# A change to a kernel

A Trainium2 kernel in raw Bass for eight cores. Each change is traced through the code before it is run; then its result is given, and at the end why.

## The inputs

From the reference program:

~~~python
D_MODEL = 1024
BATCH = 16
SEQ = 2048
DEPTH = 1
DEC_BATCH = 32
DEC_SEQ = 32
PAST_LEN = 2048
CHUNK = 64
D_LRU = D_MODEL
N_LRU_HEADS = 16
LRU_BLOCK = D_LRU // N_LRU_HEADS
LRU_C = 8.0
CONV_W = 4
POOL_WINDOWS = (2, 4, 8, 16)
N_POOL_GROUPS = len(POOL_WINDOWS)
D_POOL = D_MODEL // 2
POOL_GROUP = D_POOL // N_POOL_GROUPS
POOL_OUT_GROUP = D_MODEL // N_POOL_GROUPS
POOL_STATE = max(POOL_WINDOWS) - 1
D_PLE = 256
EPS = 1e-6
SPLITS = (D_LRU, 2 * D_LRU, 2 * D_LRU + D_POOL, 2 * D_LRU + D_POOL + D_MODEL,
          2 * D_LRU + D_POOL + 2 * D_MODEL)
IN_COLS = 2 * D_LRU + D_POOL + 3 * D_MODEL
kernel_name = "hybrid_rglru_pool_streaming_step"
def setup_inputs(seed: int = 0) -> dict:
    key = jax.random.key(seed)
    ks = jax.random.split(key, 32)
    f32 = jnp.float32
    nrm = lambda k, shape, s: jax.random.normal(k, shape, f32) * s
    a0 = jax.random.uniform(ks[13], (DEPTH, D_LRU), f32, 0.9, 0.999)
    s = a0 ** (1.0 / LRU_C)
    lru_lambda = jnp.log(s) - jnp.log1p(-s)
    return {
        "x_prompt": nrm(ks[0], (BATCH, SEQ, D_MODEL), 1.0),
        "x_sample": nrm(ks[1], (DEC_BATCH, DEC_SEQ, D_MODEL), 1.0),
        "p_prompt": nrm(ks[2], (DEPTH, BATCH, SEQ, D_PLE), 1.0),
        "p_sample": nrm(ks[3], (DEPTH, DEC_BATCH, DEC_SEQ, D_PLE), 1.0),
        "state_conv": nrm(ks[4], (DEPTH, DEC_BATCH, CONV_W - 1, D_LRU), 1.0),
        "state_lru": nrm(ks[5], (DEPTH, DEC_BATCH, D_LRU), 0.5),
        "state_pool": nrm(ks[6], (DEPTH, DEC_BATCH, POOL_STATE, D_POOL), 1.0),
        "norm_mix": 1.0 + nrm(ks[7], (DEPTH, D_MODEL), 0.05),
        "w_in": nrm(ks[8], (DEPTH, D_MODEL, IN_COLS), D_MODEL ** -0.5),
        "conv_w": nrm(ks[9], (DEPTH, CONV_W, D_LRU), CONV_W ** -0.5),
        "conv_b": nrm(ks[10], (DEPTH, D_LRU), 0.02),
        "w_rg_a": nrm(ks[11], (DEPTH, N_LRU_HEADS, LRU_BLOCK, LRU_BLOCK), LRU_BLOCK ** -0.5),
        "b_rg_a": nrm(ks[12], (DEPTH, D_LRU), 0.02),
        "w_rg_i": nrm(ks[14], (DEPTH, N_LRU_HEADS, LRU_BLOCK, LRU_BLOCK), LRU_BLOCK ** -0.5),
        "b_rg_i": nrm(ks[15], (DEPTH, D_LRU), 0.02),
        "lru_lambda": lru_lambda,
        "w_pool": nrm(ks[16], (DEPTH, N_POOL_GROUPS, POOL_GROUP, POOL_OUT_GROUP), POOL_GROUP ** -0.5),
        "b_pool": nrm(ks[17], (DEPTH, N_POOL_GROUPS, POOL_OUT_GROUP), 0.02),
        "pool_scale": 1.0 + nrm(ks[18], (DEPTH, D_MODEL), 0.1),
        "w_out": nrm(ks[19], (DEPTH, D_MODEL, D_MODEL), D_MODEL ** -0.5),
        "norm_ple": 1.0 + nrm(ks[20], (DEPTH, D_MODEL), 0.05),
        "w_ple_gate": nrm(ks[21], (DEPTH, D_MODEL, D_MODEL), D_MODEL ** -0.5),
        "w_ple": nrm(ks[22], (DEPTH, D_PLE, D_MODEL), D_PLE ** -0.5),
        "final_norm": 1.0 + nrm(ks[23], (D_MODEL,), 0.05),
    }
~~~

## The kernel

This version passes the check below. Parts that the changes do not touch are left out, as marked.

~~~python
import numpy as np
from contextlib import ExitStack
import concourse.bass as bass
import concourse.mybir as mybir
from concourse.bass_utils import run_bass_kernel_spmd
F32 = mybir.dt.float32
BF16 = mybir.dt.bfloat16
AF = mybir.ActivationFunctionType
ALU = mybir.AluOpType
NCORES = 8
EPS = 1e-6
D = 1024
IN_COLS = 5632
NM = IN_COLS // 128
RING_N = 10
NSTAGE = 6
LOOK = 7
SAMPLE = 8
G2, CW, CB, BA, BI, LAM, BP, PSC = 8, 16, 48, 56, 64, 72, 80, 88
HBA, HBI, CL, HCL, BPS = 0, 8, 16, 24, 32
EVEN = dict(halo=-0.5618, xl=0.0, copy=0.0597, save=0.5928, gl=0.1655, conv=0.1166, ml=0.2069, tgl=0.2685,
            tml=0.4572, sml=0.6266, gates=1.2168, tri=1.33, exp=2.321, ti=1.5711, min=2.3304, sqrt=2.5586,
# ... lines 23 to 25 left out
ODD = dict(halo=-0.2559, xl=0.0, copy=0.0412, save=1.1518, gl=0.0998, conv=0.2148, ml=0.2853, tgl=0.1658,
# ... lines 27 to 30 left out
OUT = dict(pb=0.68, o=0.5518, cadd=0.6414, cast=0.8392, csq=1.0673, crs=1.3206, t=1.273, pgm=2.29, th=2.4607,
           f=2.4914, gate=2.5127, res=2.52, ysq=3.0178, yrs=3.1065, fin=3.4123, store=3.7054)
L_STEPS = (("halo", "pool"), ("xl", "pe"), ("copy", "act"), ("save", "pool"), ("gl", "pe"), ("conv", "dve"),
           ("ml", "pe"), ("tgl", "act"), ("tml", "act"), ("sml", "dve"), ("xcb", "act"), ("gates", "pe"),
           ("tri", "act"), ("exp", "act"), ("ti", "dve"), ("min", "dve"), ("a2", "act"), ("sqrt", "act"),
           ("scan", "dve"), ("out", "pool"))
Q1_STEPS = (("xphalo", "pool"), ("xp", "pe"), ("xpcopy", "act"), ("win", "dve"), ("psave", "pool"), ("pl", "dve"))
Q2_STEPS = (("gp", "pe"), ("mp", "pe"), ("tgp", "act"), ("pg", "pe"), ("tmp", "act"), ("smp", "dve"),
            ("spg", "dve"), ("add", "pool"))
ENGINES = ("pe", "act", "dve", "pool", "sp")
TWO_BANKS = ("gates", "o", "pgm", "f", "wp", "sc")
EMPTIES = {("act", "copy"): ("xl",), ("act", "tgl"): ("gl",), ("act", "tml"): ("ml",), ("act", "tri"): ("gates",),
           ("act", "xpcopy"): ("xp",), ("act", "tgp"): ("gp",), ("act", "tmp"): ("mp",), ("dve", "spg"): ("pg",),
           ("dve", "cadd"): ("o",), ("act", "th"): ("pgm",), ("dve", "gate"): ("f",), ("act", "acp"): ("atr",),
           ("act", "stcp"): ("st",), ("dve", "cv"): ("cv",), ("dve", "wp"): ("wp",), ("dve", "sc"): ("sc",)}
W_COL = dict(xl=0, gl=8, ml=28, xp=16, gp=20, mp=36)
def ntiles(S):
    return 1 if S == SAMPLE else 4
A_TILES = [(S, j) for S in range(9) for j in range(ntiles(S))]
A_ORDER = list(range(16)) + [32] + list(range(16, 32))
NAT = len(A_TILES)
def base(S):
    return 20 + 8 * (S - 2)
def l_slot(S, c):
    if S == SAMPLE:
        return base(3 + c // 2) + c
    return 2 * c + S if S < 2 else base(S) + c
def q1_slot(S, g):
    if S == SAMPLE:
        return base(3 + g) + 2 * g + 1
    return 4 * g + S if S < 2 else base(S) + 2 * g + 1
def q2_slot(S, c):
    if S == SAMPLE:
        return base(3 + c // 2) + c + 2
    return 2 * c + 2 + S if S < 2 else base(S) + c + 2
def host(S, c, per=2):
    return 3 + c // per if S == SAMPLE else 0 if S < 2 else S
def plan():
    ev = []
    def at(tau, eng, step, it=0):
        ev.append((tau, len(ev), eng, step, it))
    for S in range(9):
        late = 0.003 if S == SAMPLE else 0.0
        for c in range(8):
            t = l_slot(S, c)
            F = ODD if t % 2 else EVEN
            for step, eng in L_STEPS:
                at(t + F[step] + late, eng, step, (S, c))
            t = q2_slot(S, c)
            F = ODD if t % 2 else EVEN
            for step, eng in Q2_STEPS:
                at(t + F[step] + late, eng, step, (S, c))
        for g in range(4):
            t = q1_slot(S, g)
            F = ODD if t % 2 else EVEN
            for step, eng in Q1_STEPS:
                at(t + F["win" if step == "psave" else step] + late, eng, step, (S, g))
    def a_tile(k, t2, sq, sc):
        i = A_ORDER.index(k)
        at(sq, "act", "asq", k)
# ... lines 91 to 109 left out
    for S in range(3, 8):
        for j, d in enumerate((-6, -4, -2, -1)):
            t2 = base(S) + d
            F = ODD if t2 % 2 else EVEN
# ... lines 114 to 125 left out
        for step, eng in (("pb", "pool"), ("o", "pe"), ("cadd", "dve"), ("cast", "dve"), ("csq", "act"), ("crs", "dve"),
                          ("t", "sp"), ("pgm", "pe"), ("th", "act"), ("f", "pe"), ("gate", "dve"),
                          ("res", "dve" if pi >= 29 else "pool"), ("ysq", "act"), ("yrs", "dve"), ("fin", "dve"),
                          ("store", "sp")):
# ... lines 130 to 134 left out
    for S, t in ((3, base(3) + 10.45), (7, base(7) + 12.0773), (SAMPLE, base(6) + 11.31)):
# ... lines 136 to 160 left out
    for tau, _, eng, step, it in ev:
        if step in W_COL:
# ... lines 163 to 171 left out
    def load(tau):
        nonlocal n_load, seq
        if n_load < NM and n_load < n + NSTAGE:
            at2.append((tau, 10 ** 6 + seq, "sp", "wload", n_load))
            n_load += 1
            seq += 1
# ... lines 178 to 206 left out
        _, _, eng, step, it = what
# ... lines 208 to 219 left out
    order = {e: [] for e in ENGINES}
# ... lines 221 to 226 left out
    for tau, _, eng, step, it in ev:
# ... lines 228 to 236 left out
    return order, fetch, index, last, [k for k, _ in c_order], banks
def c_buf(pi):
    return ("x", pi - 29) if 29 <= pi < 32 else ("r", pi % 3)
def build_program(stop=None):
    nc = bass.Bass("TRN2", target_bir_lowering=False)
    es = ExitStack()
    def din(name, shape, dt=F32):
        return nc.dram_tensor(name, shape, dt, kind="ExternalInput").ap()
    def dout(name, shape):
        return nc.dram_tensor(name, shape, F32, kind="ExternalOutput").ap()
# ... lines 247 to 278 left out
    d_wsc = nc.dram_tensor("win_bf16", [NM, 128, 1024], BF16, kind="Internal").ap()
    def sb(name, shape, dt=F32):
        return es.enter_context(nc.sbuf_tensor(name, shape, dt))[:]
    WOUT = sb("wout", [128, 8 * 1024], BF16)
    WPG = sb("wpg", [128, 8 * 1024], BF16)
    WPE = sb("wpe", [128, 2 * 1024], BF16)
    WA = sb("wa", [128, 8 * 128], BF16)
    WI = sb("wi", [128, 8 * 128], BF16)
    WPOOL = sb("wpool", [128, 4 * 256], BF16)
    G3 = sb("g3bc", [128, 1024])
    G1BC = sb("g1bc", [128, 1024])
    IDF = sb("identf", [128, 128])
    IDB = sb("identb", [128, 128], BF16)
    CV = sb("cvec", [128, 96])
    CV2 = sb("cvec2", [128, 40])
    INVC = sb("invc", [128, 4 * 16])
    NEGH = sb("negh", [128, 1])
    SC16 = sb("sc16", [128, 8 * 16])
    SP60 = sb("sp60", [128, 4 * 60])
    CONVH = [sb("convh%d" % c, [128, 3]) for c in range(8)]
    HST = [sb("hst%d" % c, [128, 1]) for c in range(8)]
    POOLH = [sb("poolh%d" % g, [128, 15]) for g in range(4)]
    STP = sb("stgp", [128, 92])
    STS = sb("stgs", [128, 4 * 92])
    XS = [sb("xs%d" % i, [128, 1024]) for i in range(3)]
    XRT = sb("xrt", [128, 4 * 1024])
    XR = [XRT[:, i * 1024:(i + 1) * 1024] for i in range(3)]
    TGC = XRT[:, 3072:4096]
    UB = [sb("ub%d" % i, [128, 1024], BF16) for i in range(2)]
    U2 = [sb("u2_%d" % i, [128, 1024], BF16) for i in range(2)]
    JUNK = sb("junk", [128, 1024], BF16)
    UT = [sb("ut%d" % i, [128, 8 * 512], BF16) for i in range(2)]
    MG = [sb("mg%d" % i, [128, 8 * 512], BF16) for i in range(2)]
    UTS = sb("uts", [128, 8 * 128], BF16)
    MGS = sb("mgs", [128, 8 * 128], BF16)
    RING = [sb("wr%d" % i, [128, 1024], BF16) for i in range(RING_N)]
    WKT = sb("wk", [128, 14 * 512])
    WKTS = sb("wks", [128, 12 * 128])
    XLW = [sb("xlw%d" % i, [128, 515]) for i in range(2)]
    XPW = sb("xpw", [128, 16 + 527])
    XLWS = sb("xlws", [128, 4 * 35])
    XPWS = sb("xpws", [128, 4 * 63])
    SA = sb("sa", [128, 543])
    SAS = sb("sas", [128, 4 * 63])
    XCB = [sb("xcb%d" % i, [128, 512], BF16) for i in range(2)]
    XCBS = [sb("xcbs%d" % i, [128, 128], BF16) for i in range(2)]
    PL = [sb("pl%d" % i, [128, 512], BF16) for i in range(2)]
    PLS = sb("pls", [128, 128], BF16)
    T16 = sb("t16", [128, 16])
    STA = [sb("sta%d" % i, [128, 4]) for i in range(5)]
    STC = [sb("stc%d" % i, [128, 4]) for i in range(5)]
    U2T = [sb("u2t%d" % i, [128, 8 * 128], BF16) for i in range(2)]
    P32 = [sb("p32_%d" % i, [128, 256]) for i in range(2)]
    PB = [sb("pb%d" % i, [128, 256], BF16) for i in range(2)]
    PT = [sb("pt%d" % i, [128, 256], BF16) for i in range(2)]
    ps_t = es.enter_context(nc.psum_tensor("psum", [128, 8 * 512], F32))
    PS = [ps_t[:, i * 512:(i + 1) * 512] for i in range(8)]
# ... lines 336 to 342 left out
    sc16_v = SC16.rearrange("p (c n) -> p c n", c=8)
    sp60_v = SP60.rearrange("p (g n) -> p g n", g=4)
    wpgf = WPG.bitcast(F32)
    WPGST = [wpgf[:, h * 1024:(h + 1) * 1024] for h in range(4)]
    WST = [WPGST[0], WPGST[1], XR[0], WPGST[2], WPGST[3], XR[1]]
    UST = [XR[2], TGC]
    mg0f = MG[0].bitcast(F32)
    MG0ST = [mg0f[:, h * 1024:(h + 1) * 1024] for h in range(2)]
    def ring(t, width, first, n):
        return [t[:, (first + i) * width:(first + i + 1) * width] for i in range(n)]
    ACC, TR, TI, AA, TM, TG = (ring(WKT, 512, f, n) for f, n in ((0, 2), (2, 2), (4, 2), (6, 2), (10, 3), (13, 1)))
    TG2, TM2 = (ring(WKT, 512, f, 1) for f in (8, 9))
    ACCS, TRS, TIS, AAS, TMS, TGS = (ring(WKTS, 128, f, n)
# ... lines 356 to 359 left out
    VS = TM[1]
    S1 = WKTS[:, 0:1024]
    S2 = UTS.bitcast(F32)
    order, fetch, index, last_use, c_tiles, banks = plan()
    rank = {}
    for eng in ENGINES:
        n = {}
        for step, it in order[eng]:
            n[step] = n.get(step, 0) + 1
            rank[step, it] = n[step]
    def R(step, *it):
        return rank[step, it if len(it) > 1 else it[0]]
    l_list = sorted(((S, c) for S in range(8) for c in range(8)), key=lambda v: l_slot(*v))
    q1_list = sorted(((S, g) for S in range(8) for g in range(4)), key=lambda v: q1_slot(*v))
    q2_list = sorted(((S, c) for S in range(8) for c in range(8)), key=lambda v: q2_slot(*v))
    def back(items, it, n):
        items = [(SAMPLE, i) for i in range(8)] if it[0] == SAMPLE else items
        i = items.index(it) - n
        return items[i] if i >= 0 else None
    def turn(items, it, n):
        return (it[1] if it[0] == SAMPLE else items.index(it)) % n
    names = ("warm g1row ones idf idb spread g1bc vs0 wgz negh xpz "
             "asq ars apow asc atr acp "
             "halo xl copy acc0 save gl conv ml tgl tml sml xcb gates tri exp ti min a2 sqrt mul scan hst out "
             "xphalo xp xpcopy win psave pl gp mp tgp pg tmp smp spg add "
             "pb o cadd cast csq crs cpow pgm th f gate resp resd ysq yrs ypow fin "
             "st stcp stst cv cvd cve cvf iota cvg inv wg wpmm wp scmm sc "
             "vecs wgld wpld scld g3 woutld wpeld wpg wcast_act wcast_dve").split()
    s = {n: es.enter_context(nc.semaphore(n)) for n in names}
    def slots(name, n):
        return [es.enter_context(nc.semaphore("%s%d" % (name, i))) for i in range(n)]
# ... lines 391 to 401 left out
    def xbuf(i):
        return XS[i] if i < 3 else MG0ST[i - 3] if i < 5 else (XR[2], TGC, X7)[i - 5] if i < 8 else XS[(i - 8) % 3]
    def xin(i):
        return (s_x[i], 16) if i < 8 else (s_x[(i - 8) % 3], 16 * (2 + (i - 8) // 3))
    def cbuf(pi):
        kind, b = c_buf(pi)
        return (XR if kind == "r" else XS)[b], (b if kind == "r" else 3 + b)
    c_load, y_store, n_cl = {}, {}, {}
    for step, it in order["sp"]:
        if step == "cload":
            b = cbuf(it)[1]
            n_cl[b] = n_cl.get(b, 0) + 1
            c_load[it] = y_store[it] = 16 * n_cl[b]
    def emptied(step, it, hf):
        if step == "xl":
            return s["acc0"], rank["copy", it]
        if step in ("gates", "o", "pgm", "f"):
            reader = dict(gates="tri", o="cadd", pgm="th", f="gate")[step]
            return s[reader], 2 * rank[reader, it] - 1 + hf
        if step in ("spread", "wp", "sc"):
            return s["g1bc" if step == "spread" else step], hf + 1
        reader = dict(atr="acp", gl="tgl", ml="tml", xp="xpcopy", gp="tgp", mp="tmp", pg="spg", st="stcp", cv="cv")[step]
        return s[reader], rank[reader, it]
    def bank(step, it, hf=0):
        return PS[banks[step, it, hf][0]]
    saved_at = {}
    n_save = [0] * RING_N
    for step, it in order["sp"]:
# ... lines 430 to 432 left out
    def chunk(step, it):
        n = index[host(it[0], it[1], 1 if step == "xp" else 2), W_COL[step] + it[1]]
        if n < NM:
            return n, s["wcast_act" if n % 2 else "wcast_dve"], n // 2 + 1
        r = n % RING_N
        return n, s_ring[r], 16 * ((n - r) // RING_N + 1 - (NM - 1 - r) // RING_N - 1)
    first_user = {}
    for step, it in order["pe"]:
        if step in W_COL:
            first_user.setdefault(chunk(step, it)[0], (step, it))
    def shape(S):
        return (4, 32, 128) if S == SAMPLE else (1, 512, 512)
    def seg(ap, S):
        return ap.rearrange("p (s l) -> p s l", s=shape(S)[0])
    def ut_of(S):
        return (UTS if S == SAMPLE else UT[S % 2]).rearrange("p (k n) -> p k n", k=8)
    def mg_of(S):
        return (MGS if S == SAMPLE else MG[S % 2]).rearrange("p (k n) -> p k n", k=8)
    def xlw_of(it):
        t = XLWS if it[0] == SAMPLE else XLW[l_slot(*it) % 2]
        return t.rearrange("p (s w) -> p s w", s=shape(it[0])[0])
    def xpw_of(S):
        t = XPWS if S == SAMPLE else XPW
        return t, t.rearrange("p (s w) -> p s w", s=shape(S)[0])[:, :, 16:]
    def sa_of(S):
        t = SAS if S == SAMPLE else SA
        return t, t.rearrange("p (s w) -> p s w", s=shape(S)[0])[:, :, 16:]
    def pl_of(it):
        return PLS if it[0] == SAMPLE else PL[turn(q1_list, it, 2)]
    def work(prompt, sample, items, it):
        t = sample if it[0] == SAMPLE else prompt
        return t[turn(items, it, len(t))][:, 0:shape(it[0])[2]]
    def acc_of(it):
        return work(ACC, ACCS, l_list, it)
    def tr_of(it):
        return work(TR, TRS, l_list, it)
    def ti_of(it):
        return work(TI, TIS, l_list, it)
    def aa_of(it):
        return work(AA, AAS, l_list, it)
    def tm_of(it):
        return work(TM, TMS, l_list, it)
    def tg_of(it):
        return work(TG, TGS, l_list, it)
    def xcb_of(it):
        return work(XCB, XCBS, l_list, it)
    def x_src(k):
        S, j = A_TILES[k]
        r = S * 512 + j * 128
        return d_xs[:, :] if S == SAMPLE else d_xp[r:r + 128, :]
    def p_src(k):
        S, j = A_TILES[k]
        r = S * 512 + j * 128
        return d_ps[:, :] if S == SAMPLE else d_pp[r:r + 128, :]
    def y_dst(k):
        S, j = A_TILES[k]
        r = S * 512 + j * 128
        return o_ys[:, :] if S == SAMPLE else o_yp[r:r + 128, :]
    def tg_tail(pi):
        return pi >= 29 and pi % 2 == 1
    def tgc_of(pi):
        return MG0ST[0] if tg_tail(pi) else TGC
    def res_done(pi):
        return (s["resd"], R("res", pi) - R("res", 29) + 1) if pi >= 29 else (s["resp"], R("res", pi))
    def firsts(S):
        return S in (0, 4)
    def lasts(S):
        return S in (3, 7, SAMPLE)
    def pe_program(pe):
        def take(step, it, hf=0):
            b, before = banks[step, it, hf]
            if before:
                pe.wait_ge(*emptied(*before))
            return PS[b]
        def project(step, it):
            S, c = it
            N = shape(S)[2]
            n, sem, val = chunk(step, it)
            b = take(step, it)
            ut_v = ut_of(S)
            wv = RING[n % RING_N].rearrange("p (k n) -> p k n", k=8)
            if first_user[n] == (step, it):
                pe.wait_ge(sem, val)
            for kc in range(8):
                mm = pe.matmul(b[:, 0:N], lhsT=wv[:, kc, :], rhs=ut_v[:, kc, :], start=(kc == 0), stop=(kc == 7))
            mm.then_inc(s[step], 1)
# ... lines 519 to 523 left out
        for step, it in order["pe"]:
# ... lines 525 to 544 left out
            elif step == "gates":
                S, c = it
                N = shape(S)[2]
# ... lines 548 to 553 left out
            elif step == "pg":
                S, c = it
                N = shape(S)[2]
# ... lines 557 to 589 left out
                    mm.then_inc(s["f"], 1)
            elif step == "st":
                S = it
                nseg = shape(S)[0]
                ST = STS if S == SAMPLE else STP
                pe.wait_ge(s["hst"], R("out", S, 7))
                pe.wait_ge(s["save"], R("save", S, 7))
                pe.wait_ge(s["psave"], R("psave", S, 3))
                b = take(step, it)
                for g in range(nseg):
                    mm = pe.transpose(out=b[0:92, g * 128:(g + 1) * 128], in_=ST[:, g * 92:(g + 1) * 92], identity=IDF)
                mm.then_inc(s["st"], 1)
            elif step == "cv":
                pe.wait_ge(s["idf"], 2)
# ... lines 604 to 623 left out
    def act_program(act):
        act.wait_ge(s["negh"], 1)
        act.activation(out=JUNK[:, 0:1], in_=NEGH, func=AF.Square).then_inc(s["warm"], 1)
        junk = s["warm"], 1
        for step, it in order["act"]:
# ... lines 629 to 637 left out
            elif step == "acp":
                S, j = A_TILES[it]
                act.wait_ge(s["atr"], R("atr", it))
                act.activation(out=ut_of(S)[:, :, j * 128:(j + 1) * 128],
                               in_=bank("atr", it).bitcast(BF16).rearrange("p (k n) -> p k n", k=8),
                               func=AF.Copy).then_inc(s["acp"], 1)
            elif step == "wcast":
                n = it
                act.wait_ge(s_wst[n % NSTAGE], 16 * (n // NSTAGE + 1))
                if n >= RING_N:
                    st, who = last_use[fetch[n - RING_N]]
                    act.wait_ge(s[st], rank[st, who])
                    act.wait_ge(s_save[n % RING_N], saved_at[n - RING_N])
                act.activation(out=RING[n % RING_N], in_=WST[n % NSTAGE], func=AF.Copy).then_inc(s["wcast_act"], 1)
            elif step == "copy":
                S, c = it
                nseg, L, N = shape(S)
                b = bank("xl", it)
                act.wait_ge(s["xl"], R("xl", S, c))
                if back(l_list, it, 2 if S != SAMPLE else 1):
                    was = back(l_list, it, 2 if S != SAMPLE else 1)
                    act.wait_ge(s["conv"], 3 * R("conv", *was))
                    act.wait_ge(s["save"], R("save", *was))
                act.activation(out=xlw_of(it)[:, :, 3:3 + L], in_=seg(b[:, 0:N], S), func=AF.Copy).then_inc(s["copy"], 1)
                if back(l_list, it, 2):
                    act.wait_ge(s["ti"], R("ti", *back(l_list, it, 2)))
                elif S == SAMPLE:
                    act.wait_ge(s["sc"], 2)
                else:
                    act.wait_ge(s["wg"], 2)
                act.wait_ge(s["cv"], 1)
                act.activation(out=acc_of(it), in_=b[:, 0:N], func=AF.Identity,
                               scale=CV[:, CW + 24 + c:CW + 25 + c],
                               bias=CV[:, CB + c:CB + c + 1]).then_inc(s["acc0"], 1)
            elif step == "xcb":
                act.wait_ge(s["conv"], 3 * R("conv", *it))
                if back(l_list, it, 2):
                    act.wait_ge(s["gates"], 2 * R("gates", *back(l_list, it, 2)))
                act.activation(out=xcb_of(it), in_=acc_of(it), func=AF.Copy).then_inc(s["xcb"], 1)
            elif step == "tgl":
                S, c = it
                act.wait_ge(s["gl"], R("gl", S, c))
                if back(l_list, it, 1):
                    act.wait_ge(s["sml"], R("sml", *back(l_list, it, 1)))
                if S == SAMPLE and c >= 3:
                    act.wait_ge(s["add"], R("add", S, c - 3))
                act.activation(out=tg_of(it), in_=bank("gl", it)[:, 0:shape(S)[2]], func=AF.Silu).then_inc(s["tgl"], 1)
            elif step == "tml":
                S, c = it
                act.wait_ge(s["ml"], R("ml", S, c))
                if back(l_list, it, 2 if S == SAMPLE else 3):
                    act.wait_ge(s["out"], R("out", *back(l_list, it, 2 if S == SAMPLE else 3)))
                elif S != SAMPLE:
                    act.wait_ge(s["cv"], 1)
                act.activation(out=tm_of(it), in_=bank("ml", it)[:, 0:shape(S)[2]], func=AF.Tanh,
                               scale=0.5).then_inc(s["tml"], 1)
            elif step == "tri":
                S, c = it
                N = shape(S)[2]
                act.wait_ge(s["gates"], 2 * R("gates", S, c) - 1)
                if back(l_list, it, 2):
                    act.wait_ge(s["mul"], R("scan", *back(l_list, it, 2)))
                    act.wait_ge(s["out"], R("out", *back(l_list, it, 2)))
                act.activation(out=tr_of(it), in_=bank("gates", it, 0)[:, 0:N], func=AF.Tanh, scale=0.5,
                               bias=CV2[:, HBA + c:HBA + c + 1]).then_inc(s["tri"], 1)
                act.wait_ge(s["gates"], 2 * R("gates", S, c))
                act.activation(out=ti_of(it), in_=bank("gates", it, 1)[:, 0:N], func=AF.Tanh, scale=0.5,
                               bias=CV2[:, HBI + c:HBI + c + 1]).then_inc(s["tri"], 1)
# ... lines 706 to 784 left out
            elif step == "stcp":
                S = it
                act.wait_ge(s["st"], R("st", S))
                act.wait_ge(s["pl"], R("pl", *{3: (4, 0), 7: (7, 3), SAMPLE: (7, 0)}[S]))
                if R("stcp", S) > 1:
                    act.wait_ge(s["stst"], 16 * states[S])
                n = shape(S)[0] * 128
                act.activation(out=SA[0:92, 0:n], in_=bank("st", S)[0:92, 0:n], func=AF.Copy).then_inc(s["stcp"], 1)
    n_scan = {}
    for step, it in order["dve"]:
        if step == "scan":
            n_scan[it] = (n_scan[last_scan] if n_scan else 0) + shape(it[0])[0]
            last_scan = it
    def scans(S, c):
        return n_scan[S, c]
    states, n = {}, 0
    for step, it in order["sp"]:
        if step == "stst":
            states[it] = n
            n += 3 * shape(it)[0]
    n_states = n
    def dve_program(dve):
        def rstd(st, eps):
            return dve.tensor_scalar(out=st[:, 2:3], in0=st[:, 0:1], scalar1=1.0 / D, scalar2=eps, op0=ALU.mult,
                                     op1=ALU.add)
        dve.wait_ge(s["idf"], 2)
        dve.tensor_copy(out=IDB, in_=IDF).then_inc(s["idb"], 1)
        for hf in range(2):
            dve.wait_ge(s["spread"], hf + 1)
            dve.tensor_copy(out=G1BC[:, hf * 512:(hf + 1) * 512], in_=bank("spread", 0, hf)).then_inc(s["g1bc"], 1)
        for step, it in order["dve"]:
            if step == "ars":
# ... lines 817 to 819 left out
            elif step == "asc":
# ... lines 821 to 827 left out
                dve.scalar_tensor_tensor(out=UB[i % 2], in0=xbuf(i), scalar=STA[i % 5][:, 1:2], in1=G1BC,
                                         op0=ALU.mult, op1=ALU.mult).then_inc(s["asc"], 1)
            elif step == "wcast":
                n = it
                dve.wait_ge(s_wst[n % NSTAGE], 16 * (n // NSTAGE + 1))
                if n >= RING_N:
                    st, who = last_use[fetch[n - RING_N]]
                    dve.wait_ge(s[st], rank[st, who])
                    dve.wait_ge(s_save[n % RING_N], saved_at[n - RING_N])
                dve.tensor_copy(out=RING[n % RING_N], in_=WST[n % NSTAGE]).then_inc(s["wcast_dve"], 1)
            elif step == "conv":
                S, c = it
                nseg, L, N = shape(S)
                xlw_v = xlw_of(it)
                acc_v = seg(acc_of(it), S)
                dve.wait_ge(s["halo"], R("halo", S, c))
                dve.wait_ge(s["acc0"], R("copy", S, c))
                for j in (1, 2, 3):
                    k = 3 - j
                    if j > 1:
                        dve.wait_ge(s["conv"], 3 * R("conv", S, c) - 4 + j)
                    dve.scalar_tensor_tensor(out=acc_v, in0=xlw_v[:, :, 3 - j:3 - j + L],
                                             scalar=CV[:, CW + k * 8 + c:CW + k * 8 + c + 1], in1=acc_v,
                                             op0=ALU.mult, op1=ALU.add).then_inc(s["conv"], 1)
            elif step == "sml":
                dve.wait_ge(s["tgl"], R("tgl", *it))
                dve.wait_ge(s["tml"], R("tml", *it))
                dve.scalar_tensor_tensor(out=tm_of(it), in0=tm_of(it), scalar=1.0, in1=tg_of(it), op0=ALU.add,
                                         op1=ALU.mult).then_inc(s["sml"], 1)
            elif step == "ti":
                dve.wait_ge(s["tri"], 2 * R("tri", *it))
                dve.wait_ge(s["xcb"], R("xcb", *it))
                dve.scalar_tensor_tensor(out=ti_of(it), in0=ti_of(it), scalar=1.0, in1=acc_of(it), op0=ALU.add,
                                         op1=ALU.mult).then_inc(s["ti"], 1)
            elif step == "min":
                dve.wait_ge(s["exp"], R("exp", *it))
                dve.tensor_scalar(out=aa_of(it), in0=aa_of(it), scalar1=1.0 - 2.0 ** -24, scalar2=None,
                                  op0=ALU.min).then_inc(s["min"], 1)
            elif step == "scan":
                S, c = it
                nseg, L, N = shape(S)
                ti, a2, aa = ti_of(it), tr_of(it), aa_of(it)
                dve.wait_ge(s["sqrt"], R("sqrt", S, c))
                dve.wait_ge(s["ti"], R("ti", S, c))
                if firsts(S):
                    dve.memset(a2[:, 0:1], 0.5).then_inc(s["inv"], 1)
                    dve.wait_ge(s["inv"], 6 + len([v for v in order["dve"][:order["dve"].index((step, it)) + 1]
                                                   if v[0] == "scan" and firsts(v[1][0])]))
                dve.tensor_tensor(out=ti, in0=ti, in1=a2, op=ALU.mult).then_inc(s["mul"], 1)
                dve.wait_ge(s["mul"], R("scan", S, c))
                if S != SAMPLE and not firsts(S):
                    dve.wait_ge(s["hst"], R("out", S - 1, c))
                for g in range(nseg):
                    init = 0.0 if firsts(S) else sc16_v[:, c, 12 + g:13 + g] if S == SAMPLE else HST[c]
# ... lines 882 to 884 left out
            elif step == "win":
                S, g = it
                nseg, L, N = shape(S)
                W = 15 + L
# ... lines 889 to 904 left out
            elif step == "pl":
                S, g = it
                nseg, L, N = shape(S)
                W = 15 + L
# ... lines 909 to 988 left out
            elif step == "cv2":
# ... lines 990 to 996 left out
                for g in range(4):
                    dve.tensor_scalar(out=invc_v[:, g, :], in0=invc_v[:, g, :], scalar1=float(2 ** (g + 1)),
                                      scalar2=None, op0=ALU.min).then_inc(s["inv"], 1)
                dve.wait_ge(s["inv"], 5)
                dve.reciprocal(out=INVC, in_=INVC).then_inc(s["inv"], 1)
# ... lines 1002 to 1005 left out
            elif step == "wp":
                for hf in range(2):
                    h = slice(hf * 512, (hf + 1) * 512)
                    dve.wait_ge(s["wpmm"], hf + 1)
                    dve.tensor_tensor(out=WPOOL[:, h], in0=WPA[:, h], in1=bank("wp", 0, hf),
                                      op=ALU.mult).then_inc(s["wp"], 1)
            elif step == "sc":
                dve.wait_ge(s["scmm"], 1)
                dve.tensor_copy(out=SC16, in_=bank("sc", 0, 0)[:, 0:128]).then_inc(s["sc"], 1)
                dve.wait_ge(s["scmm"], 2)
                dve.tensor_copy(out=SP60, in_=bank("sc", 0, 1)[:, 0:240]).then_inc(s["sc"], 1)
            elif step == "wpg":
                u = it
# ... lines 1019 to 1022 left out
                dve.tensor_scalar(out=wpg_v[:, u, :], in0=UST[u % 2], scalar1=CV[:, G2 + u:G2 + u + 1], scalar2=0.5,
                                  op0=ALU.mult, op1=ALU.mult).then_inc(s["wpg"], 1)
    def pool_program(pool):
        def rsqrt(st):
            return pool.tensor_tensor(out=st[:, 1:2], in0=st[:, 2:3], in1=NEGH, op=ALU.pow)
        pool.memset(P32[0][0:1, 0:128], 1.0).then_inc(s["ones"], 1)
        pool.memset(NEGH, -0.5).then_inc(s["negh"], 1)
        pool.memset(XPW[:, 0:16], 0.0).then_inc(s["xpz"], 1)
        pool.memset(XPWS.rearrange("p (s w) -> p s w", s=4)[:, :, 0:16], 0.0).then_inc(s["xpz"], 1)
        pool.memset(IDF, 1.0).then_inc(s["idf"], 1)
        pool.wait_ge(s["idf"], 1)
        pool.affine_select(out=IDF, in_=IDF, pattern=[[-1, 128]], compare_op=ALU.is_equal, fill=0.0, base=0,
                           channel_multiplier=1).then_inc(s["idf"], 1)
# ... lines 1036 to 1039 left out
        for step, it in order["pool"]:
            if step == "apow":
                i = A_ORDER.index(it)
                pool.wait_ge(s["ars"], R("ars", it))
                rsqrt(STA[i % 5]).then_inc(s["apow"], 1)
            elif step == "halo":
                S, c = it
                v = xlw_of(it)
                was = back(l_list, it, 1 if S == SAMPLE else 2)
                if was:
                    pool.wait_ge(s["conv"], 3 * R("conv", *was))
                if firsts(S):
                    pool.memset(v[:, :, 0:3], 0.0).then_inc(s["halo"], 1)
                elif S == SAMPLE:
                    pool.wait_ge(s["sc"], 1)
                    pool.tensor_copy(out=v[:, :, 0:3],
                                     in_=sc16_v[:, c, 0:12].rearrange("p (s r) -> p s r", r=3)).then_inc(s["halo"], 1)
                else:
                    pool.wait_ge(s["save"], R("save", S - 1, c))
                    pool.tensor_copy(out=v[:, :, 0:3], in_=CONVH[c].unsqueeze(1)).then_inc(s["halo"], 1)
            elif step == "save":
                S, c = it
                nseg, L, N = shape(S)
                v = xlw_of(it)
                pool.wait_ge(s["copy"], R("copy", S, c))
                if lasts(S):
                    if S == 7:
                        pool.wait_ge(s["st"], R("st", 3))
                    stv = (STS if S == SAMPLE else STP).rearrange("p (s n) -> p s n", s=nseg)
                    pool.tensor_copy(out=stv[:, :, 0:24].rearrange("p s (r c) -> p s r c", c=8)[:, :, :, c],
                                     in_=v[:, :, L:L + 3]).then_inc(s["save"], 1)
                else:
                    pool.wait_ge(s["halo"], R("halo", S, c))
                    pool.tensor_copy(out=CONVH[c].unsqueeze(1), in_=v[:, :, L:L + 3]).then_inc(s["save"], 1)
            elif step == "out":
                S, c = it
                nseg, L, N = shape(S)
                ti = ti_of(it)
                pool.wait_ge(s["scan"], scans(S, c))
                if lasts(S):
                    if S == 7:
                        pool.wait_ge(s["st"], R("st", 3))
                    stv = (STS if S == SAMPLE else STP).rearrange("p (s n) -> p s n", s=nseg)
                    pool.tensor_copy(out=stv[:, :, 84 + c:85 + c], in_=seg(ti, S)[:, :, L - 1:L]).then_inc(s["hst"], 1)
                else:
                    pool.tensor_copy(out=HST[c], in_=ti[:, N - 1:N]).then_inc(s["hst"], 1)
                pool.wait_ge(s["sml"], R("sml", S, c))
                if S == 0:
                    pool.wait_ge(s["asc"], R("asc", A_ORDER[3 + c // 4]))
                elif 2 <= S < SAMPLE and c == 0:
                    pool.wait_ge(s["o"], 2 * R("o", c_tiles.index(4 * (S - 2) + 3)))
                pool.tensor_tensor(out=mg_of(S)[:, c, :], in0=ti, in1=tm_of(it), op=ALU.mult).then_inc(s["out"], 1)
            elif step == "xphalo":
                S, g = it
                v = xpw_of(S)[1]
                was = back(q1_list, it, 1)
                if was:
                    pool.wait_ge(s["pl"], R("pl", *was))
                if firsts(S):
                    pool.memset(v[:, :, 0:15], 0.0).then_inc(s["xphalo"], 1)
                elif S == SAMPLE:
                    pool.wait_ge(s["sc"], 2)
                    pool.tensor_copy(out=v[:, :, 0:15],
                                     in_=sp60_v[:, g, :].rearrange("p (s r) -> p s r", r=15)).then_inc(s["xphalo"], 1)
# ... lines 1104 to 1150 left out
    def sp_program(sp):
# ... lines 1152 to 1154 left out
        for step, it in order["sp"]:
# ... lines 1156 to 1226 left out
            elif step == "stst":
                S = it
# ... lines 1229 to 1277 left out
    def _(e):
        sp_program(e)
    @block.tensor
    def _(e):
        pe_program(e)
    @block.scalar
    def _(e):
        act_program(e)
    @block.vector
    def _(e):
        dve_program(e)
    @block.gpsimd
    def _(e):
        pool_program(e)
    es.close()
    return nc
_CACHE = {}
def _get_program():
    if "nc" not in _CACHE:
        _CACHE["nc"] = build_program()
    return _CACHE["nc"]
def kernel(x_prompt, x_sample, p_prompt, p_sample, state_conv, state_lru, state_pool,
# ... lines 1300 to 1324 left out
    R = res.results
# ... lines 1326 to 1335 left out
~~~

## The check

Each version is built for the chip and then run in the instruction-level simulator with its race detector on. The run must end, and the outputs must be finite and agree with the reference within bounds. A version can fail by a data race, a semaphore race, a deadlock, NaN or inf, wrong values, a read of memory that it has not written, or a refusal by the build. The simulator fills memory that was never written with NaN and refuses most reads of bytes that still belong to an earlier tile. The race detector takes semaphore waits and drains, with what follows from them, as order. Queue order serves between TensorE's matmuls and transposes, except in the row-tile case below; on another engine it does not order a compute instruction's write after an earlier compute instruction's read, whatever the distance. It also counts as data races, when nothing orders them, two engines on one PSUM bank and 32-partition quadrant, reads included; two matmuls from different row tiles of one tiling mode into one bank and quadrant; and two Pool instructions in which different Q7 cores both read or both write the same 16 partitions, the cores being counted from each operand's start partition. A wait on an engine's compute instruction covers its earlier compute instructions. Most reads of SBUF or PSUM bytes last written under another tensor's name are refused, padding included.

## Change 1, to the kernel above

~~~diff
--- before.py
+++ after.py
@@ -39,7 +39,7 @@
             ("spg", "dve"), ("add", "pool"))
 ENGINES = ("pe", "act", "dve", "pool", "sp")
 TWO_BANKS = ("gates", "o", "pgm", "f", "wp", "sc")
-EMPTIES = {("act", "copy"): ("xl",), ("act", "tgl"): ("gl",), ("act", "tml"): ("ml",), ("act", "tri"): ("gates",),
+EMPTIES = {("dve", "conv"): ("xl",), ("act", "tgl"): ("gl",), ("act", "tml"): ("ml",), ("act", "tri"): ("gates",),
            ("act", "xpcopy"): ("xp",), ("act", "tgp"): ("gp",), ("act", "tmp"): ("mp",), ("dve", "spg"): ("pg",),
            ("dve", "cadd"): ("o",), ("act", "th"): ("pgm",), ("dve", "gate"): ("f",), ("act", "acp"): ("atr",),
            ("act", "stcp"): ("st",), ("dve", "cv"): ("cv",), ("dve", "wp"): ("wp",), ("dve", "sc"): ("sc",)}
@@ -63,6 +63,10 @@
     if S == SAMPLE:
         return base(3 + c // 2) + c + 2
     return 2 * c + 2 + S if S < 2 else base(S) + c + 2
+def firsts(S):
+    return S in (0, 4)
+def lasts(S):
+    return S in (3, 7, SAMPLE)
 def host(S, c, per=2):
     return 3 + c // per if S == SAMPLE else 0 if S < 2 else S
 def plan():
@@ -75,7 +79,8 @@
             t = l_slot(S, c)
             F = ODD if t % 2 else EVEN
             for step, eng in L_STEPS:
-                at(t + F[step] + late, eng, step, (S, c))
+                if S == SAMPLE or step != "halo" and (step != "save" or not lasts(S)):
+                    at(t + F[step] + late, eng, step, (S, c))
             t = q2_slot(S, c)
             F = ODD if t % 2 else EVEN
             for step, eng in Q2_STEPS:
@@ -314,7 +319,7 @@
     RING = [sb("wr%d" % i, [128, 1024], BF16) for i in range(RING_N)]
     WKT = sb("wk", [128, 14 * 512])
     WKTS = sb("wks", [128, 12 * 128])
-    XLW = [sb("xlw%d" % i, [128, 515]) for i in range(2)]
+    HC = [sb("hc%d" % c, [128, 3]) for c in range(8)]
     XPW = sb("xpw", [128, 16 + 527])
     XLWS = sb("xlws", [128, 4 * 35])
     XPWS = sb("xpws", [128, 4 * 63])
@@ -380,7 +385,7 @@
         return (it[1] if it[0] == SAMPLE else items.index(it)) % n
     names = ("warm g1row ones idf idb spread g1bc vs0 wgz negh xpz "
              "asq ars apow asc atr acp "
-             "halo xl copy acc0 save gl conv ml tgl tml sml xcb gates tri exp ti min a2 sqrt mul scan hst out "
+             "halo xl copy acc0 tail hc save gl conv ml tgl tml sml xcb gates tri exp ti min a2 sqrt mul scan hst out "
              "xphalo xp xpcopy win psave pl gp mp tgp pg tmp smp spg add "
              "pb o cadd cast csq crs cpow pgm th f gate resp resd ysq yrs ypow fin "
              "st stcp stst cv cvd cve cvf iota cvg inv wg wpmm wp scmm sc "
@@ -414,7 +419,7 @@
             c_load[it] = y_store[it] = 16 * n_cl[b]
     def emptied(step, it, hf):
         if step == "xl":
-            return s["acc0"], rank["copy", it]
+            return s["conv"], convs(*it)
         if step in ("gates", "o", "pgm", "f"):
             reader = dict(gates="tri", o="cadd", pgm="th", f="gate")[step]
             return s[reader], 2 * rank[reader, it] - 1 + hf
@@ -440,6 +445,9 @@
     for step, it in order["pe"]:
         if step in W_COL:
             first_user.setdefault(chunk(step, it)[0], (step, it))
+    tails = {it: i + 1 for i, it in enumerate(it for st, it in order["act"] if st == "copy" and it[0] != SAMPLE)}
+    hcs = {it: i for i, it in enumerate(it for st, it in order["pool"] if st == "save" and it[0] != SAMPLE)}
+    n_prompt_copy = {c: rank["copy", (SAMPLE, c)] - c - 1 for c in range(8)}
     def shape(S):
         return (4, 32, 128) if S == SAMPLE else (1, 512, 512)
     def seg(ap, S):
@@ -448,9 +456,7 @@
         return (UTS if S == SAMPLE else UT[S % 2]).rearrange("p (k n) -> p k n", k=8)
     def mg_of(S):
         return (MGS if S == SAMPLE else MG[S % 2]).rearrange("p (k n) -> p k n", k=8)
-    def xlw_of(it):
-        t = XLWS if it[0] == SAMPLE else XLW[l_slot(*it) % 2]
-        return t.rearrange("p (s w) -> p s w", s=shape(it[0])[0])
+    xlws_v = XLWS.rearrange("p (s w) -> p s w", s=4)
     def xpw_of(S):
         t = XPWS if S == SAMPLE else XPW
         return t, t.rearrange("p (s w) -> p s w", s=shape(S)[0])[:, :, 16:]
@@ -494,10 +500,6 @@
         return MG0ST[0] if tg_tail(pi) else TGC
     def res_done(pi):
         return (s["resd"], R("res", pi) - R("res", 29) + 1) if pi >= 29 else (s["resp"], R("res", pi))
-    def firsts(S):
-        return S in (0, 4)
-    def lasts(S):
-        return S in (3, 7, SAMPLE)
     def pe_program(pe):
         def take(step, it, hf=0):
             b, before = banks[step, it, hf]
@@ -593,7 +595,10 @@
                 nseg = shape(S)[0]
                 ST = STS if S == SAMPLE else STP
                 pe.wait_ge(s["hst"], R("out", S, 7))
-                pe.wait_ge(s["save"], R("save", S, 7))
+                if S == SAMPLE:
+                    pe.wait_ge(s["save"], R("save", S, 7))
+                else:
+                    pe.wait_ge(s["tail"], tails[S, 7])
                 pe.wait_ge(s["psave"], R("psave", S, 3))
                 b = take(step, it)
                 for g in range(nseg):
@@ -654,11 +659,11 @@
                 nseg, L, N = shape(S)
                 b = bank("xl", it)
                 act.wait_ge(s["xl"], R("xl", S, c))
-                if back(l_list, it, 2 if S != SAMPLE else 1):
-                    was = back(l_list, it, 2 if S != SAMPLE else 1)
-                    act.wait_ge(s["conv"], 3 * R("conv", *was))
-                    act.wait_ge(s["save"], R("save", *was))
-                act.activation(out=xlw_of(it)[:, :, 3:3 + L], in_=seg(b[:, 0:N], S), func=AF.Copy).then_inc(s["copy"], 1)
+                if S == SAMPLE:
+                    if c:
+                        act.wait_ge(s["conv"], convs(S, c - 1))
+                        act.wait_ge(s["save"], R("save", S, c - 1))
+                    act.activation(out=xlws_v[:, :, 3:3 + L], in_=seg(b[:, 0:N], S), func=AF.Copy).then_inc(s["copy"], 1)
                 if back(l_list, it, 2):
                     act.wait_ge(s["ti"], R("ti", *back(l_list, it, 2)))
                 elif S == SAMPLE:
@@ -669,8 +674,17 @@
                 act.activation(out=acc_of(it), in_=b[:, 0:N], func=AF.Identity,
                                scale=CV[:, CW + 24 + c:CW + 25 + c],
                                bias=CV[:, CB + c:CB + c + 1]).then_inc(s["acc0"], 1)
+                if S != SAMPLE and not lasts(S):
+                    if not firsts(S):
+                        act.wait_ge(s["save"], R("save", S - 1, c))
+                    act.activation(out=CONVH[c], in_=b[:, N - 3:N], func=AF.Copy).then_inc(s["tail"], 1)
+                elif S != SAMPLE:
+                    if S == 7:
+                        act.wait_ge(s["st"], R("st", 3))
+                    act.activation(out=STP[:, 0:24].rearrange("p (r c) -> p r c", c=8)[:, :, c], in_=b[:, N - 3:N],
+                                   func=AF.Copy).then_inc(s["tail"], 1)
             elif step == "xcb":
-                act.wait_ge(s["conv"], 3 * R("conv", *it))
+                act.wait_ge(s["conv"], convs(*it))
                 if back(l_list, it, 2):
                     act.wait_ge(s["gates"], 2 * R("gates", *back(l_list, it, 2)))
                 act.activation(out=xcb_of(it), in_=acc_of(it), func=AF.Copy).then_inc(s["xcb"], 1)
@@ -797,6 +811,13 @@
             last_scan = it
     def scans(S, c):
         return n_scan[S, c]
+    n_conv, n = {}, 0
+    for step, it in order["dve"]:
+        if step == "conv":
+            n += 3 if it[0] == SAMPLE or firsts(it[0]) else 4
+            n_conv[it] = n
+    def convs(S, c):
+        return n_conv[S, c]
     states, n = {}, 0
     for step, it in order["sp"]:
         if step == "stst":
@@ -838,17 +859,26 @@
             elif step == "conv":
                 S, c = it
                 nseg, L, N = shape(S)
-                xlw_v = xlw_of(it)
-                acc_v = seg(acc_of(it), S)
-                dve.wait_ge(s["halo"], R("halo", S, c))
+                acc = acc_of(it)
+                n = convs(S, c) - (3 if S == SAMPLE or firsts(S) else 4)
                 dve.wait_ge(s["acc0"], R("copy", S, c))
+                if S == SAMPLE:
+                    dve.wait_ge(s["halo"], R("halo", S, c))
+                elif not firsts(S):
+                    dve.wait_ge(s["save"], R("save", S - 1, c))
+                    dve.tensor_tensor(out=acc[:, 0:3], in0=acc[:, 0:3], in1=HC[c], op=ALU.add).then_inc(s["conv"], 1)
+                    n += 1
                 for j in (1, 2, 3):
-                    k = 3 - j
-                    if j > 1:
-                        dve.wait_ge(s["conv"], 3 * R("conv", S, c) - 4 + j)
-                    dve.scalar_tensor_tensor(out=acc_v, in0=xlw_v[:, :, 3 - j:3 - j + L],
-                                             scalar=CV[:, CW + k * 8 + c:CW + k * 8 + c + 1], in1=acc_v,
-                                             op0=ALU.mult, op1=ALU.add).then_inc(s["conv"], 1)
+                    w = CV[:, CW + (3 - j) * 8 + c:CW + (3 - j) * 8 + c + 1]
+                    if j > 1 or S != SAMPLE and not firsts(S):
+                        dve.wait_ge(s["conv"], n)
+                    if S == SAMPLE:
+                        dve.scalar_tensor_tensor(out=seg(acc, S), in0=xlws_v[:, :, 3 - j:3 - j + L], scalar=w,
+                                                 in1=seg(acc, S), op0=ALU.mult, op1=ALU.add).then_inc(s["conv"], 1)
+                    else:
+                        dve.scalar_tensor_tensor(out=acc[:, j:N], in0=bank("xl", it)[:, 0:N - j], scalar=w,
+                                                 in1=acc[:, j:N], op0=ALU.mult, op1=ALU.add).then_inc(s["conv"], 1)
+                    n += 1
             elif step == "sml":
                 dve.wait_ge(s["tgl"], R("tgl", *it))
                 dve.wait_ge(s["tml"], R("tml", *it))
@@ -1044,33 +1074,31 @@
                 rsqrt(STA[i % 5]).then_inc(s["apow"], 1)
             elif step == "halo":
                 S, c = it
-                v = xlw_of(it)
-                was = back(l_list, it, 1 if S == SAMPLE else 2)
-                if was:
-                    pool.wait_ge(s["conv"], 3 * R("conv", *was))
-                if firsts(S):
-                    pool.memset(v[:, :, 0:3], 0.0).then_inc(s["halo"], 1)
-                elif S == SAMPLE:
-                    pool.wait_ge(s["sc"], 1)
-                    pool.tensor_copy(out=v[:, :, 0:3],
-                                     in_=sc16_v[:, c, 0:12].rearrange("p (s r) -> p s r", r=3)).then_inc(s["halo"], 1)
-                else:
-                    pool.wait_ge(s["save"], R("save", S - 1, c))
-                    pool.tensor_copy(out=v[:, :, 0:3], in_=CONVH[c].unsqueeze(1)).then_inc(s["halo"], 1)
+                if c:
+                    pool.wait_ge(s["conv"], convs(S, c - 1))
+                pool.wait_ge(s["sc"], 1)
+                pool.tensor_copy(out=xlws_v[:, :, 0:3],
+                                 in_=sc16_v[:, c, 0:12].rearrange("p (s r) -> p s r", r=3)).then_inc(s["halo"], 1)
+            elif step == "save" and it[0] == SAMPLE:
+                S, c = it
+                pool.wait_ge(s["copy"], R("copy", S, c) - n_prompt_copy[c])
+                stv = STS.rearrange("p (s n) -> p s n", s=4)
+                pool.tensor_copy(out=stv[:, :, 0:24].rearrange("p s (r c) -> p s r c", c=8)[:, :, :, c],
+                                 in_=xlws_v[:, :, 32:35]).then_inc(s["save"], 1)
             elif step == "save":
                 S, c = it
-                nseg, L, N = shape(S)
-                v = xlw_of(it)
-                pool.wait_ge(s["copy"], R("copy", S, c))
-                if lasts(S):
-                    if S == 7:
-                        pool.wait_ge(s["st"], R("st", 3))
-                    stv = (STS if S == SAMPLE else STP).rearrange("p (s n) -> p s n", s=nseg)
-                    pool.tensor_copy(out=stv[:, :, 0:24].rearrange("p s (r c) -> p s r c", c=8)[:, :, :, c],
-                                     in_=v[:, :, L:L + 3]).then_inc(s["save"], 1)
-                else:
-                    pool.wait_ge(s["halo"], R("halo", S, c))
-                    pool.tensor_copy(out=CONVH[c].unsqueeze(1), in_=v[:, :, L:L + 3]).then_inc(s["save"], 1)
+                h, hc = CONVH[c], HC[c]
+                pool.wait_ge(s["tail"], tails[S, c])
+                if not firsts(S):
+                    pool.wait_ge(s["conv"], convs(S, c))
+                w = [CV[:, CW + k * 8 + c:CW + k * 8 + c + 1] for k in range(3)]
+                pool.tensor_scalar(out=hc, in0=h, scalar1=w[0], scalar2=None, op0=ALU.mult).then_inc(s["hc"], 1)
+                pool.wait_ge(s["hc"], 2 * hcs[S, c] + 1)
+                pool.scalar_tensor_tensor(out=hc[:, 0:2], in0=h[:, 1:3], scalar=w[1], in1=hc[:, 0:2], op0=ALU.mult,
+                                          op1=ALU.add).then_inc(s["hc"], 1)
+                pool.wait_ge(s["hc"], 2 * hcs[S, c] + 2)
+                pool.scalar_tensor_tensor(out=hc[:, 0:1], in0=h[:, 2:3], scalar=w[2], in1=hc[:, 0:1], op0=ALU.mult,
+                                          op1=ALU.add).then_inc(s["save"], 1)
             elif step == "out":
                 S, c = it
                 nseg, L, N = shape(S)
~~~

### Trace

1. The hunks in order.
- `EMPTIES`: bank "xl" is released at DVE `conv`, no longer at ACT `copy`.
- `firsts`/`lasts` move to module level.
- `plan`: prompt `halo` events go, and prompt `save` goes for S in (3, 7).
- Buffers: XLW (two [128, 515]) is replaced by HC, eight [128, 3].
- Semaphores `tail` and `hc` are added.
- `emptied("xl")` becomes `s["conv"], convs(*it)`.
- New counters: `tails`, `hcs`, `n_prompt_copy`.
- `xlw_of` is replaced by `xlws_v`.
- PE `st`: prompt waits `tail` in place of `save`.
- ACT `copy`: the prompt copy to SBUF goes; a tail read from the bank to CONVH or STP is added after `acc0`.
- `xcb` waits `convs`; `n_conv` counts 3 or 4 per item.
- DVE `conv`: prompt reads the bank directly and adds HC.
- Pool `halo` becomes sample only; prompt `save` computes HC.

2. Conv counts. Do the waits match the increments? `n = convs(S, c) - (3 ... else 4)` is the value before the item.
- (0,0): base 0. j=1 has no conv wait and reaches 1; j=2 waits 1; j=3 waits 2; total 3, as `n_conv` says.
- (1,0): the `tensor_tensor` reaches 4 if it is second in order; then j=1 waits 4, j=2 waits 5, j=3 waits 6; total 7.
- Sample: three steps, with no wait before j=1 beyond acc0 and halo.
The in-place chain on acc is ordered at each step. The counts agree.

3. Arithmetic. Output t needs w[3-j]·x[t-j]. The prompt form adds `bank[:, 0:N-j]` into `acc[:, j:N]`, which is right inside the tile. Elements 0..2 need history h = x[-3..-1]: position 0 takes w0·h0 + w1·h1 + w2·h2, position 1 takes w0·h1 + w1·h2, position 2 takes w0·h2. The Pool writes hc = w0·h, giving position 0 w0·h0, position 1 w0·h1, position 2 w0·h2; then hc[0:2] += w1·h[1:3], and hc[0] += w2·h2. All three positions match. The operands `CV[:, CW + k*8 + c]` for k = 0, 1, 2 match the old `k = 3 - j`.

4. HC and CONVH lifetimes. Who writes HC[c] before conv reads it? conv(1,c) waits `save` at R(save, 0, c), and that save's last instruction carries the increment. Both `hc` waits use 2·hcs+1 and 2·hcs+2, and every prompt save increments `hc` twice, so they fit. Rewriting HC at save(1,c) waits `convs(1,c)`.
At S=4 the conv wait is skipped, while conv(3,c) read HC[c]. save(4,c) waits tail(4,c), an ACT instruction after an acc0 that waited `ti` of two items back: (3,6) for c=0, which on DVE lies after conv(3,0). A wait on an engine's compute instruction covers its earlier compute instructions, so that reuse is ordered.
CONVH[c] is rewritten by ACT after `save(S-1,c)`; at S=4, through conv(3,c), which waited save(2,c). Closed as well.

5. Copy and save counters. `s["copy"]` is now incremented only by sample items, and `rank["copy", (SAMPLE, c)] - c - 1` takes off the prompt copies before them, leaving c+1. `save` still gets one increment per listed event, in Pool order, so its ranks hold. `halo` likewise lists only sample events. For S=3 and 7 the `st` transpose waits `tails[S, 7]`, which covers the earlier tails on ACT. STP for S=7 is guarded by `s["st"]` at R(st, 3).

6. Engine legality. Conv takes in0 from PSUM, in1 from SBUF: one PSUM tensor input on VectorE. ACT reads PSUM and writes SBUF. The Pool instructions touch only HC, CONVH and CV, all SBUF. The new Pool form `scalar_tensor_tensor` is not covered by a statement in the Trainium skill.

7. Order of events. Could save(0,c) and conv(1,c) deadlock? Slot of (0,c) is 2c, EVEN save at +0.5928; conv(1,c) lies at slot 2c+1, ODD +0.2148, which is 1.2148 from 2c. The save comes first and depends only on its tail. save(1,c) at +1.1518 follows its own conv at +0.2148. No cycle shows in the printed lines.

8. The bank of xl. Two engines now read it. ACT runs `act.activation(out=acc_of(it), in_=b[:, 0:N] ...).then_inc(s["acc0"], 1)` and then `act.activation(out=CONVH[c], in_=b[:, N - 3:N] ...).then_inc(s["tail"], 1)`. DVE waits `dve.wait_ge(s["acc0"], R("copy", S, c))` and, for (0,0), goes straight to j=1 reading `bank("xl", it)[:, 0:511]`. Is the tail read ordered with that? acc0 has fired before the tail read, so the wait says nothing about it. No DVE line waits `tail`. For (1,0) the extra wait is `save` of (0,0), which covers tail(0,0), not tail(1,0).
In the other direction, ACT does not wait `conv(0,0)` before its tail. For S=3 and 7 the STP read stands in the same place, with the same gap.
The PSUM page of the Trainium skill puts ScalarE and VectorE reads of one bank and 32-partition quadrant at once among collisions, disjoint columns included. All 128 partitions are used, so all four quadrants are shared. The pair is unordered already for the first prompt item, (0,0).

9. Could the tail be ordered with PE's next use? `emptied` returns only `conv`, and conv does not wait the tail, so the next PE write into that bank has no edge printed here from the tail read either. Other waits of PE on later ACT work may cover it; for the collision in step 8 that makes no difference.

10. Weighing. Counts, arithmetic and buffer reuse hold. The unordered ACT tail read against DVE conv reads in one PSUM bank exists from the first item, whatever the timing, since the detector goes by semaphore order. No earlier refusal or deadlock follows from the printed lines. The expected first failure is a data race on the xl bank.

Verdict before the run: it fails with a data race (chance of passing: 5 in 100).

### Result

The version was refused by the build.

~~~text
ValueError: I-14397: Engine Pool is invalid for TensorScalarPtr instruction. Must be DVE. A scalar_tensor_tensor runs only on the Vector engine (DVE), and the compiler refuses the program. Use nc.vector.scalar_tensor_tensor
  line 1325, in _get_program: _CACHE["nc"] = build_program()
  line 1317, in build_program: @block.gpsimd
  line 1319, in _: pool_program(e)
  line 1097, in pool_program: pool.scalar_tensor_tensor(out=hc[:, 0:2], in0=h[:, 1:3], scalar=w[1], in1=hc[:, 0:2], op0=ALU.mult,
~~~

## Trying a fix

The message refuses Engine Pool for a TensorScalarPtr instruction at line 1097, the first `pool.scalar_tensor_tensor` of the new prompt `save`; such an instruction must run on DVE. Step 6 left that form open. The change put two of them on Pool, so the one for `hc[:, 0:1]` has the same fault. The `pool.tensor_scalar` above also takes its scalar from `CV`; the builder let it pass. A repair must form HC on Pool from `tensor_tensor` alone: products w[k]·h[t+k] in a 3 by 3 grid, then two adds. That keeps the work off DVE. Hidden behind the refusal stands step 8's race: ACT's `tail` read and DVE's conv reads share the xl bank unordered. Prompt conv must wait `tails[S, c]`, which also orders the tail before PE's reuse, since PE waits `convs`.

~~~diff
--- before.py
+++ after.py
@@ -320,5 +320,5 @@
     WKT = sb("wk", [128, 14 * 512])
     WKTS = sb("wks", [128, 12 * 128])
-    HC = [sb("hc%d" % c, [128, 3]) for c in range(8)]
+    HC = [sb("hc%d" % c, [128, 9]) for c in range(8)]
     XPW = sb("xpw", [128, 16 + 527])
     XLWS = sb("xlws", [128, 4 * 35])
@@ -863,9 +863,12 @@
                 n = convs(S, c) - (3 if S == SAMPLE or firsts(S) else 4)
                 dve.wait_ge(s["acc0"], R("copy", S, c))
+                if S != SAMPLE:
+                    dve.wait_ge(s["tail"], tails[S, c])
                 if S == SAMPLE:
                     dve.wait_ge(s["halo"], R("halo", S, c))
                 elif not firsts(S):
                     dve.wait_ge(s["save"], R("save", S - 1, c))
-                    dve.tensor_tensor(out=acc[:, 0:3], in0=acc[:, 0:3], in1=HC[c], op=ALU.add).then_inc(s["conv"], 1)
+                    dve.tensor_tensor(out=acc[:, 0:3], in0=acc[:, 0:3], in1=HC[c][:, 0:3],
+                                      op=ALU.add).then_inc(s["conv"], 1)
                     n += 1
                 for j in (1, 2, 3):
@@ -1092,12 +1095,13 @@
                 if not firsts(S):
                     pool.wait_ge(s["conv"], convs(S, c))
-                w = [CV[:, CW + k * 8 + c:CW + k * 8 + c + 1] for k in range(3)]
-                pool.tensor_scalar(out=hc, in0=h, scalar1=w[0], scalar2=None, op0=ALU.mult).then_inc(s["hc"], 1)
-                pool.wait_ge(s["hc"], 2 * hcs[S, c] + 1)
-                pool.scalar_tensor_tensor(out=hc[:, 0:2], in0=h[:, 1:3], scalar=w[1], in1=hc[:, 0:2], op0=ALU.mult,
-                                          op1=ALU.add).then_inc(s["hc"], 1)
-                pool.wait_ge(s["hc"], 2 * hcs[S, c] + 2)
-                pool.scalar_tensor_tensor(out=hc[:, 0:1], in0=h[:, 2:3], scalar=w[2], in1=hc[:, 0:1], op0=ALU.mult,
-                                          op1=ALU.add).then_inc(s["save"], 1)
+                hv = hc.rearrange("p (k t) -> p k t", t=3)
+                wv = CV[:, CW:CW + 24].rearrange("p (k c) -> p k c", c=8)
+                for t in range(3):
+                    pool.tensor_tensor(out=hv[:, 0:3 - t, t], in0=h[:, t:3], in1=wv[:, 0:3 - t, c],
+                                       op=ALU.mult).then_inc(s["hc"], 1)
+                pool.wait_ge(s["hc"], 4 * hcs[S, c] + 3)
+                pool.tensor_tensor(out=hc[:, 0:2], in0=hc[:, 0:2], in1=hc[:, 3:5], op=ALU.add).then_inc(s["hc"], 1)
+                pool.wait_ge(s["hc"], 4 * hcs[S, c] + 4)
+                pool.tensor_tensor(out=hc[:, 0:1], in0=hc[:, 0:1], in1=hc[:, 6:7], op=ALU.add).then_inc(s["save"], 1)
             elif step == "out":
                 S, c = it
~~~

Pool keeps only `tensor_tensor`, a form the kernel already uses there. Each save now raises `hc` four times, so the waits are 4·hcs+3 and 4·hcs+4; `save` still rises once. HC holds nine columns, far less than XLW freed. Waiting for `tail` orders the two bank readers, and each tail depends only on earlier saves or on `st` of 3, so no cycle appears. The left-out bank plan is the remaining risk, and it looks small. Chance of passing: 84 in 100.

The patched version passed the check.

The run confirms the patched version in the simulator; it was not run on a chip. The patch cures the refusal and orders the two bank readers, giving up the overlap of each tail read with its conv. The prompt `acc0` wait is now redundant. "must form HC on Pool from `tensor_tensor` alone" is too strong: DVE accepts `scalar_tensor_tensor`, and the builder let `tensor_scalar` pass. No run tested the tail wait or that replacement alone.

## Why change 1 failed

The rule that decides comes from the message alone: `scalar_tensor_tensor` is an instruction of the Vector engine, and the build refuses it on Pool before any simulation. Before the change these lines were safe because the history reached conv through XLW: Pool only copied or zeroed the three columns, and every multiply-add on them was a `dve.` call.

On a chip. The build refuses this version, so no program exists and nothing reaches a chip.

The trace in hindsight. Step 6 stopped short. It flagged the new Pool form `scalar_tensor_tensor` and left it there, with memory legality checked but not whether Pool accepts the instruction. Step 10 then claimed "No earlier refusal or deadlock follows from the printed lines" and expected a data race as the first failure; the build refusal came first. In the printed passing kernel, every `scalar_tensor_tensor` is a `dve.` call, while the printed Pool code uses `tensor_tensor`, `tensor_copy`, `memset` and `affine_select`. That made the form new to its engine and an open build risk, to be ranked ahead of any run-time fault.

The race of step 8 is real in the printed code but was never reached by a run: `acc0` can fire before the tail read, and no DVE line waits for that item's `tail` before conv reads the bank. The patched version does not have it, since its prompt conv waits `s["tail"], tails[S, c]`; through that wait, the `conv` release in step 9 covers the tail read too. The counts of steps 2, 4 and 5 recheck for the version traced; in the patched version `hc` rises four times per prompt save.

To carry over. When a change moves arithmetic to another engine, check each instruction form for that engine before weighing races: `scalar_tensor_tensor` is refused on Pool, and a build refusal precedes any run-time fault.
